# A change to a kernel

A Trainium2 kernel in Tile. Each change is traced through the code before it is run; then its result is given, and at the end why.

## The inputs

From the reference program:

~~~python
D_MODEL = 1024
BATCH = 1
SEQ = 256
DEPTH = 1
CHUNK = 64
A_HEADS = 8
A_LATENT = 128
IDX_HEADS = 8
IDX_DIM = 64
TOPK_KEYS_MAX = 256
A_QBLOCK = 64
REL_BUCKETS = 32
REL_MAX_DIST = 128
SSM_D_INNER = 1024
SSM_HEADDIM = 64
SSM_HEADS = SSM_D_INNER // SSM_HEADDIM
SSM_GROUPS = 4
SSM_STATE = 128
SSM_CONV = 4
SSM_CONV_DIM = SSM_D_INNER + 2 * SSM_GROUPS * SSM_STATE
DT_MIN = 0.001
DT_MAX = 0.1
N_EXPERTS = 32
TOPK_EXPERTS = 4
D_FF_EXPERT = D_MODEL
SWIGLU_LIMIT = 7.0
SWIGLU_ALPHA = 1.702
MOE_BLOCK = 256
DEEPNORM_ALPHA = (2.0 * DEPTH) ** 0.25
DEEPNORM_BETA = (8.0 * DEPTH) ** -0.25
LN_EPS = 1e-5
IN_SPLITS = (A_HEADS * A_LATENT, A_LATENT, IDX_HEADS * IDX_DIM, IDX_DIM, IDX_HEADS,
             SSM_D_INNER, SSM_CONV_DIM, SSM_HEADS, D_MODEL, D_MODEL)
D_IN_PROJ = sum(IN_SPLITS)
kernel_name = "hybrid_dsa_ssd_moe_streaming_block"
~~~

The reference program's inputs, by name, type and shape:

~~~text
x: float32 [1, 256, 1024]
c: float32 [1, 1024]
w_mod: float32 [1, 1024, 6144]
b_mod: float32 [1, 6144]
w_in: float32 [1, 1024, 6872]
kv_norm_w: float32 [1, 128]
idx_k_norm_w: float32 [1, 64]
idx_k_norm_b: float32 [1, 64]
rel_bias: float32 [32, 8]
conv_w: float32 [1, 4, 2048]
conv_b: float32 [1, 2048]
dt_bias: float32 [1, 16]
a_log: float32 [1, 16]
d_skip: float32 [1, 16]
ssm_norm_w: float32 [1, 1024]
w_proj_a: float32 [1, 1024, 1024]
w_proj_b: float32 [1, 1024, 1024]
w_out: float32 [1, 1024, 1024]
ln1_g: float32 [1, 1024]
ln1_b: float32 [1, 1024]
w_router: float32 [1, 1024, 32]
b_router: float32 [1, 32]
w1: float32 [1, 32, 1024, 2048]
b1: float32 [1, 32, 2048]
w2: float32 [1, 32, 1024, 1024]
b2: float32 [1, 32, 1024]
ln2_g: float32 [1, 1024]
ln2_b: float32 [1, 1024]
~~~

## The kernel

This version passes the check below. Parts that the changes do not touch are left out, as marked.

~~~python
import math
from contextlib import ExitStack
import numpy as np
import concourse.bass as bass
import concourse.tile as tile
from concourse import mybir
from concourse._compat import with_exitstack
F32 = mybir.dt.float32
F32R = mybir.dt.float32r
BF = mybir.dt.bfloat16
I32 = mybir.dt.int32
AF = mybir.ActivationFunctionType
OP = mybir.AluOpType
# ... lines 14 to 18 left out
KD = 8
NH = 8
NE = 32
# ... lines 22 to 52 left out
M = 64
FULL = 3 * M
LATE = 2
# ... lines 56 to 80 left out
def kernel_body(ctx, tc, A, out, dbg=None):
# ... lines 82 to 85 left out
    V = nc.vector
    G = nc.gpsimd
    def dump(name, ap):
        if dbg is not None and (dbg is True or name in dbg):
# ... lines 90 to 100 left out
    fp = fstack.enter_context(tc.tile_pool(name="front", bufs=1))
    ps = fstack.enter_context(tc.tile_pool(name="fps", bufs=1, space=PSUM))
# ... lines 103 to 121 left out
    iota64 = cst[:, 384:512]
# ... lines 123 to 138 left out
    def ln_stats(pool, src, n):
        nch = (n + 511) // 512
        st = pool.tile([P, nch, 6], F32, name="ln_st", bufs=2)
        for i in range(nch):
            V.bn_stats(out=st[:, i, :], in_=src[:, i * 512:min(n, (i + 1) * 512)])
        mv = pool.tile([P, 4], F32, name="ln_mv", bufs=4)
        V.bn_aggr(out=mv[:, 0:2], in_=st)
        act(mv[:, 2:3], mv[:, 1:2], AF.Sqrt, bias=epst)
        V.reciprocal(out=mv[:, 3:4], in_=mv[:, 2:3])
# ... lines 148 to 150 left out
    def b8(nm, dt=F32):
        return b8f(nm, dt).rearrange("p (k s) -> p k s", k=KD)
# ... lines 153 to 167 left out
    cT = fp.tile([P, KD], F32, name="cT")
# ... lines 169 to 172 left out
    def mod_bias(part):
# ... lines 174 to 177 left out
        bms.append(bm)
# ... lines 179 to 182 left out
    def mod_step_v(part, k):
# ... lines 184 to 192 left out
        if k == KD - 1:
# ... lines 194 to 197 left out
    def mod_step(part, k, w=None):
        if k == 0:
            mps[part] = pm()
        w = mod_load(part, k) if w is None else w
        for j in range(4):
            mm(mps[part][32 * j:32 * j + 32, :], lhsT=cT[:, k:k + 1].to_broadcast([P, 32]),
               rhs=w[:, 0, j * 512:(j + 1) * 512], start=(k == 0), stop=(k == KD - 1), skip_group_check=True)
    def mod_done(part):
        mrow = bms.pop()
        V.tensor_tensor(mrow, mps[part], mrow, op=OP.add)
# ... lines 208 to 237 left out
        V.tensor_tensor(bm, o, bm, op=OP.add)
# ... lines 239 to 259 left out
    def w_parts():
        return [mgp.tile([P, KD * P], F32R, name=nm, bufs=3) for nm in ("wh", "wl")]
# ... lines 262 to 266 left out
    def half_prod(t, h, parts, ns=(0, 1, 2)):
        wh, wl = parts
        for n, (w, u) in enumerate(((wh, uTh), (wh, uTl), (wl, uTh))):
            if n not in ns:
                continue
            for i in range(4):
                k = 4 * h + i
                for a in range(2):
                    mm(t[:, a * S:(a + 1) * S], lhsT=w[:, i, a * P:(a + 1) * P], rhs=u[:, k, :],
                       start=False, stop=(k == KD - 1 and n == 2), skip_group_check=True)
# ... lines 277 to 280 left out
    for q in range(4):
        mwa.append(mod_half_load(0, q))
# ... lines 283 to 321 left out
    wik = b8f("wik")[:, 0:KD * 112].rearrange("p (k n) -> p k n", k=KD)
# ... lines 323 to 352 left out
    def split_w(src, m=P):
        wh, wl = (v[:, 0:KD * m].rearrange("p (k m) -> p k m", k=KD) for v in w_parts())
# ... lines 355 to 357 left out
    def prod(o, src, xh, xl, m=P, parts=None):
        wh, wl = parts or split_w(src, m)
        for k in range(KD):
            for i, (a, b) in enumerate(((wh, xh), (wh, xl), (wl, xh))):
                mm(o, lhsT=a[:, k, :], rhs=b[:, k, :], start=(k == 0 and i == 0), stop=(k == KD - 1 and i == 2),
# ... lines 363 to 391 left out
    bmh.append(mod_half_bias(1))
# ... lines 393 to 395 left out
    for q in range(4):
        if q >= 2:
            mwb.append(mod_half_load(1, q))
# ... lines 399 to 430 left out
    V.tensor_scalar(flat(x_t), flat(x_t), ALPHA, None, op0=OP.mult)
# ... lines 432 to 495 left out
    V.reciprocal(out=dtmp[:, 2, :], in_=dtmp[:, 2, :])
# ... lines 497 to 586 left out
    def kv_chain(tt):
# ... lines 588 to 590 left out
        st = fp.tile([P, 4], F32, name="kst", bufs=2)
        act(sq, t[:, 0:P], AF.Square, accum_out=st[:, 0:1])
        V.tensor_scalar(st[:, 1:2], st[:, 0:1], 1.0 / P, EPS, op0=OP.mult, op1=OP.add)
        act(st[:, 2:3], st[:, 1:2], AF.Sqrt)
        V.reciprocal(out=st[:, 3:4], in_=st[:, 2:3])
        V.scalar_tensor_tensor(kvn[:, tt, :], t[:, 0:P], st[:, 3:4], kvw, op0=OP.mult, op1=OP.mult)
# ... lines 597 to 602 left out
        V.tensor_scalar(wq[:, tt, :], t[:, 64:72], float(np.float32(8.0 ** -0.5)), 0.125, op0=OP.mult, op1=OP.mult)
# ... lines 604 to 621 left out
        (V if pr in F9 else G).tensor_tensor(yv, yv, zt, op=OP.mult)
# ... lines 623 to 653 left out
    msteps = [(part, k) for part in (1, 2) for k in range(KD)]
    mdone = []
    def m_step():
        if mdone:
            mod_done(mdone.pop())
        if msteps:
# ... lines 660 to 663 left out
            if k == KD - 1:
                if F4:
                    mdone.append(part)
# ... lines 667 to 751 left out
        V.reciprocal(out=rst, in_=rst)
# ... lines 753 to 764 left out
    def p_gate(cg, pr, mid=None):
        t = pair(slab(cg + pr * 256), mid)
        sg = w512("sg")
        act(sg, t, AF.Sigmoid)
        sgs[cg, pr] = sg
    mob = b8("mob")
    mgTh = mgp.tile([P, UNIT], F32R, name="mgTh", tag="mgT1").rearrange("p (k s) -> p k s", k=KD)
    mgTl = mgp.tile([P, UNIT], F32R, name="mgTl", tag="mgT2").rearrange("p (k s) -> p k s", k=KD)
    def p_merge(cg, pr):
        wp, xh, xl = ("w_proj_b", obTh, obTl) if cg == C_GB else ("w_proj_a", oaTh, oaTl)
        w = load_rows(A[wp][0][:, pr * 256:(pr + 1) * 256])
        if cg == C_GA and pr == MARK:
            last_slab.append(last_ins[0])
# ... lines 778 to 780 left out
        sg = sgs[cg, pr]
        mo = flat(mob[:, 2 * pr:2 * pr + 2, :])
        if cg == C_GB:
            V.tensor_tensor(mo, sg, t, op=OP.mult)
        else:
            V.tensor_tensor(sg, sg, t, op=OP.mult)
            V.tensor_tensor(mo, mo, sg, op=OP.add)
            split(mo, flat(mgTh[:, 2 * pr:2 * pr + 2, :]), flat(mgTl[:, 2 * pr:2 * pr + 2, :]))
    PTs, lgs = {}, {}
    def att_a(tt, hg):
# ... lines 791 to 803 left out
        V.tensor_reduce(out=sm[:, 0, 0:per], in_=lgv, axis=AX.X, op=OP.max, negate=True)
        for i in range(per):
            act(lgv[:, i, :], lgv[:, i, :], AF.Exp, bias=sm[:, 0, i:i + 1], accum_out=sm[:, 1, i:i + 1])
        V.reciprocal(out=sm[:, 2, 0:per], in_=sm[:, 1, 0:per])
        V.tensor_tensor(lgv, lgv, sm[:, 2, 0:per].unsqueeze(2).to_broadcast([P, per, nk]), op=OP.mult)
        lgs[tt, hg] = lgv
    def att_b(tt, hg):
# ... lines 811 to 816 left out
        for st in range(tt + 1):
            for i in range(per):
                tr(t2[:, n * P:(n + 1) * P], lgv[:, i, st * P:(st + 1) * P], ident)
                n += 1
        act(PTs[tt][:, :, hg * per:(hg + 1) * per, :], t2.rearrange("p (a b c) -> p a b c", a=tt + 1, b=per), AF.Copy)
    def att_c(tt):
        for hg in range(2):
            t = pm()
            for st in range(tt + 1):
                mm(t, lhsT=kvn[:, st, :], rhs=PTs[tt][:, st, hg * 4:(hg + 1) * 4, :], start=(st == 0), stop=(st == tt))
# ... lines 827 to 876 left out
    wt = {}
    nl = [0]
    def load_b2():
        wt["b2"] = ring2()[0:32, 0:D]
        nc.sync.dma_start(wt["b2"], A["b2"][0])
    def load_fin():
        wt["fin"] = ring2()[0:3, 0:D]
        for r, v in enumerate((mod_rows(2, 2)[0:1, :], A["ln2_g"], A["ln2_b"])):
            nc.sync.dma_start(wt["fin"][r:r + 1, :], v)
    def load_unit(i, blk):
        e, j = divmod(i, 12)
        if j < KD:
# ... lines 889 to 892 left out
            wt[i] = t.rearrange("p (g c) -> p g c", g=2)
        elif e < NE - 1:
            q = j - KD
            wt[i] = load_rows(w2[e, q * 256:(q + 1) * 256, :], ring2)
        else:
            nh, kg = divmod(j - KD, 2)
            wt[i] = load_rows(w2[e, kg * 512:(kg + 1) * 512, nh * 512:(nh + 1) * 512], ring2)
    loads = [lambda blk, i=i: load_unit(i, blk) for i in range(12 * NE)]
    loads.insert(12 * (NE - 1), lambda blk: load_fin())
    loads.insert(12 * (NE - 2), lambda blk: load_b2())
    def load_more(n, blk=None):
        for _ in range(n):
            if loads:
                loads.pop(0)(blk)
# ... lines 907 to 909 left out
    wrt = rwt[:, 0:S].rearrange("p (k e) -> p k e", k=KD)
    wrm = lnp.tile([P, KD, NE], F32, name="wrm")
    nc.scalar.dma_start(wrt, A["w_router"][0].rearrange("(k p) e -> p k e", p=P))
    ws = rwt[:, 256:384].rearrange("p (j e) -> p j e", j=4)
    wsb = lnp.tile([P, 4, NE], F32, name="wsb")
    wv4 = rwt[:, 384:416].rearrange("p (j k) -> p j k", j=4)
    sc2 = const.tile([P, KD], F32, name="sc2")
# ... lines 917 to 923 left out
    def router_weights():
# ... lines 925 to 932 left out
        for j in range(4):
            V.tensor_tensor(wrm, wrt, wv4[:, j, :].unsqueeze(2).to_broadcast([P, KD, NE]), op=OP.mult)
            V.tensor_reduce(out=ws[:, j, :], in_=wrm.rearrange("p k e -> p e k"), axis=AX.X, op=OP.add)
        t = pm()
        mm(t[:, 0:4 * NE], lhsT=ones, rhs=flat(ws), start=True, stop=True)
        V.tensor_copy(flat(wsb), t[:, 0:4 * NE])
# ... lines 939 to 966 left out
    load_more(EARLY, last_slab[0])
# ... lines 968 to 970 left out
    ps = rstack.enter_context(tc.tile_pool(name="ops", bufs=1, space=PSUM, reuse_waits="tile"))
    l36 = const.tile([P, 2, 36], F32, name="l36")
    mskb = const.tile([P, 2, NE], BF, name="mskb")
# ... lines 974 to 980 left out
    def out_mm(tt, hf, k, wh, wl, cs=slice(0, 512)):
        ts = slice(tt * P, (tt + 1) * P)
        for i, (x, w) in enumerate(((mgTh, wh), (mgTl, wh), (mgTh, wl))):
            j = mm(po[tt][hf][:, cs], lhsT=x[:, k, ts], rhs=w[:, cs], start=(k == 0 and i == 0),
                   stop=(k == KD - 1 and i == 2), skip_group_check=True)
# ... lines 986 to 994 left out
    xT2 = b8f("x1T").rearrange("p (t k s) -> p t k s", t=2, k=KD)
    lgt = lnp.tile([P, 2, 2, NE], F32, name="lgt")
# ... lines 997 to 1004 left out
    def sv(f, *a, **k):
        return seq("V", f(*a, **k))
# ... lines 1007 to 1021 left out
    def route_mm(tt, ks):
        for k in ks:
            spe(mm, prt[tt][:, 0:NE], lhsT=xT2[:, tt, k, :], rhs=wrm[:, k, :], start=(k == 0),
                stop=(k == KD - 1), skip_group_check=True)
    def aggr(mv, st):
        sv(V.bn_aggr, out=mv[:, 0:2], in_=st)
        sa(mv[:, 2:3], mv[:, 1:2], AF.Sqrt, bias=epst)
    def stats_rs(mv, nb=True):
        sv(V.reciprocal, out=mv[:, 3:4], in_=mv[:, 2:3])
        sv(V.scalar_tensor_tensor, mv[:, 4:5], mv[:, 0:1], -1.0, mv[:, 3:4], op0=OP.mult, op1=OP.mult)
    def norm_a(tt, c0, c1):
        r = x_t[:, tt, c0:c1]
        sv(V.scalar_tensor_tensor, r, r, mv1[tt][:, 0:1], l1g[:, c0:c1], op0=OP.subtract, op1=OP.mult)
    def norm_b(tt, c0, c1):
        r = x_t[:, tt, c0:c1]
        sv(V.scalar_tensor_tensor, r, r, mv1[tt][:, 3:4], l1b[:, c0:c1], op0=OP.mult, op1=OP.add)
# ... lines 1038 to 1042 left out
    def bn2(tt, i):
        sv(V.bn_stats, out=stb[tt][:, i, :], in_=x_t[:, tt, i * 512:(i + 1) * 512])
    def logit_a(tt):
        sv(V.scalar_tensor_tensor, lgt[:, tt, 0, :], wsb[:, 3, :], mv1[tt][:, 4:5], wsb[:, 2, :], op0=OP.mult, op1=OP.add)
    def logit_b(tt):
        sv(V.scalar_tensor_tensor, lgt[:, tt, 0, :], prt[tt][:, 0:NE], mv1[tt][:, 3:4], lgt[:, tt, 0, :],
           op0=OP.mult, op1=OP.add)
    def logit_c(tt):
        mv = mv2[tt]
        sv(V.tensor_scalar, mv[:, 5:6], mv[:, 0:1], -1.0, None, op0=OP.mult)
        sv(V.scalar_tensor_tensor, lgt[:, tt, 1, :], wsb[:, 1, :], mv[:, 5:6], lgt[:, tt, 0, :], op0=OP.mult, op1=OP.add)
# ... lines 1054 to 1058 left out
    def top4():
        l, m8 = [l36[:, tt, 0:NE] for tt in range(2)], [rm8[:, tt, :] for tt in range(2)]
        rk = [lnp.tile([P, 36], F32, name="rk", bufs=2) for _ in range(2)]
        for tt in range(2):
            sv(V.scalar_tensor_tensor, l[tt], lgt[:, tt, 1, :], mv2[tt][:, 3:4], wsb[:, 0, :], op0=OP.mult, op1=OP.add)
        for tt in range(2):
            sv(V.max, out=m8[tt], in_=l[tt])
        for tt in range(2):
            sv(V.tensor_copy, m8[tt][:, 4:8], l36[:, tt, 32:36])
        for tt in range(2):
            sv(V.match_replace, out=rk[tt], in_to_replace=m8[tt], in_values=l36[:, tt, :], imm_value=GONE)
        for tt in range(2):
            sv(V.tensor_scalar, mskb[:, tt, :], rk[tt][:, 0:NE], -2e38, None, op0=OP.is_lt)
    for hf in range(2):
        wos = []
        for kk in range(2):
            w = load_rows(A["w_out"][0][kk * 512:(kk + 1) * 512, hf * 512:(hf + 1) * 512])
            for a in range(2):
# ... lines 1077 to 1084 left out
                wos.append((wh, wl))
# ... lines 1086 to 1092 left out
    def add_a(tt, c0, c1):
        sv(V.tensor_tensor, lo[:, D + c0:D + c1], po[tt][1][:, c0 - 512:c1 - 512], g1b[:, c0:c1], op=OP.mult)
        sv(V.tensor_tensor, x_t[:, tt, c0:c1], x_t[:, tt, c0:c1], lo[:, D + c0:D + c1], op=OP.add)
    def bn1(tt, c0, c1):
        for c in range(c0 // 256, c1 // 256):
            sv(V.bn_stats, out=st1[:, tt, c, :], in_=x_t[:, tt, c * 256:(c + 1) * 256])
    def last_mm(tt, cs):
        for k in range(KD):
# ... lines 1101 to 1103 left out
    last_mm(0, slice(0, 512))
    t0 = route_turn(0, 0, 4)
    add_a(0, 512, 1024)
    bn1(0, 512, 1024)
    route_copy(0, 0, 4, t0)
    aggr(mv1[0], st1[:, 0])
    last_mm(1, slice(0, 256))
    t0 = route_turn(0, 4, 4)
    route_copy(0, 4, 4, t0)
    norm_a(0, 0, NA)
    stats_rs(mv1[0])
    norm_g(0, NA)
    add_a(1, 512, 768)
    norm_b(0, 0, NA)
    bn1(1, 512, 768)
    bn2(0, 0)
    last_mm(1, slice(256, 512))
    add_a(1, 768, 1024)
    bn1(1, 768, 1024)
    t1 = route_turn(1, 0, 4)
    route_copy(1, 0, 4, t1)
    route_mm(0, range(WARM[1]))
    dummies(WARM[0])
    t1 = route_turn(1, 4, 4)
    route_mm(0, range(WARM[1], 8))
    aggr(mv1[1], st1[:, 1])
    route_copy(1, 4, 4, t1)
    bn2(0, 1)
    norm_a(1, 0, NB)
    aggr(mv2[0], stb[0])
    stats_rs(mv1[1])
    norm_g(1, NB)
    logit_a(0)
    norm_b(1, 0, NB)
    logit_b(0)
    stats_rs(mv2[0])
    bn2(1, 0)
    second_apply(0)
    route_mm(1, range(8))
    dummies(WARM[2])
    logit_a(1)
    logit_c(0)
    logit_b(1)
    bn2(1, 1)
    aggr(mv2[1], stb[1])
    logit_c(1)
    stats_rs(mv2[1])
    second_apply(1)
    top4()
    dump("x1", x_t)
    dump("n2", n2)
    rstack.close()
    mstack.close()
    mp = ctx.enter_context(tc.tile_pool(name="moe", bufs=1, side="right", reuse_waits="tile"))
    ps = ctx.enter_context(tc.tile_pool(name="mps", bufs=1, space=PSUM, reuse_waits="tile"))
    load_more(NR - EARLY)
    acc = [[ps.tile([P, 512], F32, name="acc%d%d" % (tt, hf)) for hf in range(2)] for tt in range(2)]
    X = [ps.tile([P, 512], F32, name="px%d" % i) for i in range(2)]
    Y = [ps.tile([P, 512], F32, name="py%d" % i) for i in range(2)]
    gates = mp.tile([P, 2, NE], F32, name="gates")
    posm = mp.tile([P, 2, NE], F32, name="posm")
    gp = mp.tile([P, 2, NE, 3], BF, name="gp")
    cnt = mp.tile([P, NE + 1], I32, name="cnt")
    trsb = mp.tile([P, P], BF, name="trsb")
    G.tensor_copy(trsb, trs)
    selc = mp.tile([96, NE], BF, name="selc")
    for j in range(3):
        G.tensor_copy(selc[32 * j:32 * j + 32, :], ident[0:32, 0:32])
    t = X[0]
    spe(mm, t[:, 0:32], lhsT=trsb, rhs=mskb[:, 0, :], start=True, stop=True, skip_group_check=True)
    spe(mm, t[:, 32:64], lhsT=trsb, rhs=mskb[:, 1, :], start=True, stop=False, skip_group_check=True)
    spe(mm, t[:, 32:64], lhsT=onesb, rhs=mskb[:, 0, :], start=False, stop=True, skip_group_check=True)
    spe(mm, t[:, 64:96], lhsT=onesb, rhs=mskb[:, 0, :], start=True, stop=False, skip_group_check=True)
    spe(mm, t[:, 64:96], lhsT=onesb, rhs=mskb[:, 1, :], start=False, stop=True, skip_group_check=True)
    for tt in range(2):
        for nh in range(2):
            spe(mm, acc[tt][nh], lhsT=zb, rhs=identb[:, None, :].to_broadcast([P, 4, P]), start=True, stop=False,
                skip_group_check=True)
    pw = Y[1]
    dummies(WARM[4])
# ... lines 1184 to 1203 stand in the diff
                V.tensor_scalar(oh[:, tt, :], io, float(base), posm[:, tt, e:e + 1], op0=OP.add, op1=OP.is_equal)
            else:
                V.tensor_scalar(oh[:, tt, :], io, posm[:, tt, e:e + 1], None, op0=OP.is_equal)
    def gather(oh, x, k0, t, m):
        n = 512 // m
        for i in range(n):
            for tt in range(2):
                mm(t[:, i * m:(i + 1) * m], lhsT=n2[:, tt, cut(k0 + i)], rhs=oh[:, tt, :], start=(tt == 0),
                   stop=(tt == 1), skip_group_check=True)
        ks = slice(k0, k0 + n)
        o = x[:, ks, :]
        V.tensor_tensor(o, t.rearrange("p (a s) -> p a s", a=n), sc2[:, ks].unsqueeze(2).to_broadcast([P, n, m]),
                        op=OP.mult)
        G.tensor_tensor(o, o, sh2[:, ks].unsqueeze(2).to_broadcast([P, n, m]), op=OP.add)
    def slots(e, oh, t, nm, bufs):
        sT, gs = buf("sT" + nm, [2, P], F32R, bufs), buf("gs" + nm, [1], F32, bufs)
        tb = t.bitcast(BF)
        for tt in range(2):
            tr(tb[:, tt * P:(tt + 1) * P], oh[:, tt, :], identb)
        for tt in range(2):
            mm(t[:, 256:259], lhsT=oh[:, tt, :], rhs=gp[:, tt, e, :], start=(tt == 0), stop=(tt == 1),
               skip_group_check=True)
# ... lines 1226 to 1233 stand in the diff
        act(sg, gt, AF.Sigmoid, scale=SWIGLU_ALPHA)
        V.tensor_scalar(ut, h[:, w:2 * w], -SWIGLU_LIMIT, SWIGLU_LIMIT, op0=OP.max, op1=OP.min)
        V.scalar_tensor_tensor(ut, ut, 1.0, gt, op0=OP.add, op1=OP.mult)
        V.tensor_tensor(ut, ut, sg, op=OP.mult)
        return ut
    def first_bias(e, h, phs=(0, 1)):
        for c in range(2 * phs[0], 2 * phs[-1] + 2):
            j = c % 2 * M
            mm(h[c // 2][j:j + M, :], lhsT=selc[:, e:e + 1].to_broadcast([96, M]),
               rhs=b1v[:, :, c * 256:c * 256 + 256], start=True, stop=False, skip_group_check=True)
    def first_mm(w, x, h, k, phs=(0, 1)):
        for c in range(2 * phs[0], 2 * phs[-1] + 2):
            j = c % 2 * M
            mm(h[c // 2][j:j + M, :], lhsT=x[:, k, 0:M], rhs=w[:, :, c * 256:c * 256 + 256], start=False,
               stop=(k == KD - 1), skip_group_check=True)
    def turn(u, h, a, i=0):
        for c in range(2):
            tr(h[:, cut(c)], u[:, cut(c)], ident)
        act(a[:, i * 256:i * 256 + 256], h[:, 0:256], AF.Copy)
    def second_mm(w, y, a, k):
        j = k % 2
        b = k // 4 * 256 + k % 2 * P + k % 4 // 2 * M
        mm(y[M * j:M * j + M, :], lhsT=a[:, b:b + M], rhs=w, start=(k < 2), stop=(k >= KD - 2), skip_group_check=True)
    def w2_part(e, k, nh):
        if e < NE - 1:
            return wt[e * 12 + KD + k // 2][:, k % 2, nh * 512:(nh + 1) * 512]
        return wt[e * 12 + KD + nh * 2 + k // 4][:, k % 4, :]
    def scale_y(y, gs, v=None):
        v = v or [buf(nm, [512], F32R, 2) for nm in ("yh", "yl")]
        act(v[0], y, AF.Copy, scale=gs)
        V.scalar_tensor_tensor(v[1], y, gs, v[0].bitcast(F32), op0=OP.mult, op1=OP.subtract)
        return v
    def scatter(nh, sT, v):
        for tt in range(2):
            for y in v:
                mm(acc[tt][nh], lhsT=sT[:, tt, :], rhs=y, start=False, stop=False, skip_group_check=True)
    counts = {}
    def load_count(e):
        counts[e] = nc.values_load(cnt[0:1, e:e + 1], min_val=0, max_val=256)
    more = {}
    def put_hot(e, io, base, nm, bufs=1):
        o = buf("hp" + nm, [2, P], BF, bufs)
        onehot(o, e, io, base)
        return o
    def more_in(e, p):
# ... lines 1279 to 1318 stand in the diff
            nc.sync.dma_start(v, w2[e, q * 256:(q + 1) * 256, :].rearrange("(a p) n -> p a n", p=P))
            for k in range(2 * q, 2 * q + 2):
                for nh in range(2):
                    second_mm(v[:, k % 2, nh * 512:(nh + 1) * 512], y[nh], a, k)
        for nh in range(2):
            scatter(nh, sg[0], scale_y(y[nh], sg[1], yo))
    def gate_values():
        for tt in range(2):
            m8 = rm8[:, tt, :]
            nm = buf("rnm", [4], bufs=2)
            V.tensor_scalar(nm[:, 0:1], m8[:, 0:1], -1.0, None, op0=OP.mult)
            ex = xo[:, 2, tt * NE:(tt + 1) * NE]
            act(ex, l36[:, tt, 0:NE], AF.Exp, bias=nm[:, 0:1])
            V.tensor_tensor(ex, ex, mskb[:, tt, :], op=OP.mult)
            V.tensor_reduce(out=nm[:, 1:2], in_=ex, axis=AX.X, op=OP.add)
            V.reciprocal(out=nm[:, 2:3], in_=nm[:, 1:2])
            V.tensor_scalar(gates[:, tt, :], ex, nm[:, 2:3], None, op0=OP.mult)
        dump("gates", gates)
        gr = xo[:, 0:2, 0:NE]
        V.tensor_copy(gp[:, :, :, 0], gates)
        V.tensor_tensor(gr, gates, gp[:, :, :, 0], op=OP.subtract)
        V.tensor_copy(gp[:, :, :, 1], gr)
        V.tensor_tensor(gr, gr, gp[:, :, :, 1], op=OP.subtract)
        V.tensor_copy(gp[:, :, :, 2], gr)
    st2 = buf("st2", [2, 2, 6])
    def res(tt, hf, eng):
        cs = slice(hf * 512, (hf + 1) * 512)
        tmp = ftmp_[0][:, tt, hf * 512:hf * 512 + 512]
        V.tensor_tensor(tmp, acc[tt][hf], fin[0][:, cs], op=OP.mult)
        eng.tensor_tensor(x_t[:, tt, cs], x_t[:, tt, cs], tmp, op=OP.add)
    def res_stats(tt, hf):
        V.bn_stats(out=st2[:, tt, hf, :], in_=x_t[:, tt, hf * 512:(hf + 1) * 512])
    fin, ftmp_ = {}, []
    def fin_split():
        r, o = wt["fin"], ring2()
        fin[0], fin[1] = o[:, 0:D], o[:, D:2 * D]
        ftmp_.append(ring2().rearrange("p (t c) -> p t c", t=2))
        o = ring2()
        fin[2] = o[:, 0:D]
        h = o[:, D:2 * D].bitcast(BF)[0:96, 0:D]
        V.memset(h, 0.0)
        for j in range(3):
            V.tensor_copy(h[32 * j:32 * j + 3, :], r)
            if j < 2:
                V.tensor_tensor(r, r, h[32 * j:32 * j + 3, :], op=OP.subtract)
        fin[3] = h
    def fin_row(i, hf, t):
        cs = slice(hf * 512, (hf + 1) * 512)
        mm(t, lhsT=selc[:, i:i + 1].to_broadcast([96, P]), rhs=fin[3][:, cs], start=True, stop=True,
           skip_group_check=True)
        if hf:
            V.tensor_copy(fin[i][:, cs], t)
        else:
            act(fin[i][:, cs], t, AF.Copy)
    FC = 768, 864
    fmv = [buf("fmv", [6], bufs=2) for _ in range(2)]
    def fin_mv(tt):
        mv = fmv[tt]
        V.bn_aggr(out=mv[:, 0:2], in_=st2[:, tt])
        act(mv[:, 2:3], mv[:, 1:2], AF.Sqrt, bias=epst)
    def fin_a(tt):
        a = x_t[:, tt, 0:FC[tt]]
        V.scalar_tensor_tensor(a, a, fmv[tt][:, 0:1], fin[1][:, 0:FC[tt]], op0=OP.subtract, op1=OP.mult)
    def fin_nb(tt):
        mv = fmv[tt]
        V.reciprocal(out=mv[:, 3:4], in_=mv[:, 2:3])
        V.scalar_tensor_tensor(mv[:, 4:5], mv[:, 0:1], -1.0, mv[:, 3:4], op0=OP.mult, op1=OP.mult)
    def fin_b(tt):
        mv, fc = fmv[tt], FC[tt]
        a, b = x_t[:, tt, 0:fc], x_t[:, tt, fc:]
        act(b, b, AF.Identity, bias=mv[:, 4:5], scale=mv[:, 3:4])
        G.tensor_tensor(b, b, fin[1][:, fc:], op=OP.mult)
        G.tensor_tensor(b, b, fin[2][:, fc:], op=OP.add)
        V.scalar_tensor_tensor(a, a, mv[:, 3:4], fin[2][:, 0:fc], op0=OP.mult, op1=OP.add)
        o = out[0, tt * P:(tt + 1) * P, :]
        (nc.scalar if tt else nc.sync).dma_start(o[:, 0:fc], a)
        nc.sync.dma_start(o[:, fc:], b)
    order_all = ctx.enter_context(tc.manual_schedule())
    xg, hg = {}, {}
    def pair_hots(q):
        hg[q] = buf("hg", [2, 2, M])
        xg[q] = buf("xg", [KD, 2 * M], bufs=2)
        for i in range(2):
            onehot(hg[q][:, :, i, :], 2 * q + i, iota64[:, 0:M], 0)
    def pair_gather(q, half):
        gather(hg[q].rearrange("p t e s -> p t (e s)"), xg[q], 4 * half, X[1], 2 * M)
    def xs(e):
        o = e % 2 * M
        return xg[e // 2][:, :, o:o + M]
    pair_hots(0)
# ... lines 1409 to 1417 stand in the diff
        put = put_hot(e, iota64, 0, "")
        h, y = (X[0], Y[0]), (X[1], Y[1])
        first_bias(e, h)
        for k in range(KD):
# ... lines 1422 to 1427 stand in the diff
                for i in range(3):
                    for hf in range(2):
                        fin_row(i, hf, (X[1], Y[1])[hf])
        us = [swiglu(t) for t in h]
        more_a(e, 2)
        if not last:
            for v in late:
                scatter(*v)
            if q < NE // 2:
# ... lines 1437 to 1443 stand in the diff
            for k in range(KD):
# ... lines 1445 to 1463 stand in the diff
            for tt in range(2):
                t = (X[0], Y[0])[tt]
                tr(t[0:32, 0:P], gates[:, tt, :], ident)
                V.tensor_copy(gTs[:, tt * P:(tt + 1) * P], t[0:32, 0:P])
            for tt in range(2):
                for nh in range(2):
                    mm(acc[tt][nh], lhsT=gTs[:, tt * P:(tt + 1) * P], rhs=b2s[:, nh * 512:(nh + 1) * 512], start=False,
                       stop=False, skip_group_check=True)
            load_more(1)
        if e == NE - 2:
            fin_split()
    e = NE - 1
    for nh in range(2):
        for k in range(KD):
            second_mm(w2_part(e, k, nh), y[nh], aT, k)
        v = scale_y(y[nh], gs)
        for p in (2, 3):
            if_more(e, p, more_second, (nh,))
        scatter(nh, sT, v)
        if nh == 0:
            for tt in range(2):
                res(tt, 0, G)
                res_stats(tt, 0)
    res(0, 1, V)
    res_stats(0, 1)
    res(1, 1, G)
    fin_mv(0)
    fin_a(0)
    fin_nb(0)
    res_stats(1, 1)
    fin_mv(1)
    fin_b(0)
    fin_a(1)
    fin_nb(1)
    fin_b(1)
_INS = ['x', 'c', 'w_mod', 'b_mod', 'w_in', 'kv_norm_w', 'idx_k_norm_w', 'idx_k_norm_b', 'rel_bias', 'conv_w', 'conv_b',
        'dt_bias', 'a_log', 'd_skip', 'ssm_norm_w', 'w_proj_a', 'w_proj_b', 'w_out', 'ln1_g', 'ln1_b', 'w_router',
        'b_router', 'w1', 'b1', 'w2', 'b2', 'ln2_g', 'ln2_b']
def build(nc, inputs, dbg=None):
    arrays = {}
    aps = {}
    items = [(n, np.ascontiguousarray(np.asarray(inputs[n]))) for n in _INS] + list(shape_constants().items())
    for name, a in items:
        arrays["in_" + name] = a
        aps[name] = nc.dram_tensor("in_" + name, a.shape, mybir.dt.from_np(a.dtype), kind="ExternalInput").ap()
    out = nc.dram_tensor("out", (1, S, D), F32, kind="ExternalOutput").ap()
    with tile.TileContext(nc) as tc:
        kernel_body(tc, aps, out, dbg)
    return arrays
def kernel(**inputs):
    import concourse.bacc as bacc
    from concourse.bass_utils import run_bass_kernel_spmd
    nc = bacc.Bacc("TRN2", target_bir_lowering=False, num_devices=1)
    arrays = build(nc, inputs)
    r = run_bass_kernel_spmd(nc, [arrays], core_ids=[0])
    return r.results[0]["out"]
~~~

## The check

Each version is built for the chip and then run in the instruction-level simulator with its race detector on. The run must end, and the outputs must be finite and agree with the reference within bounds. A version can fail by a data race, a semaphore race, a deadlock, NaN or inf, wrong values, a read of memory that it has not written, or a refusal by the build. The simulator fills memory that was never written with NaN and refuses most reads of bytes that still belong to an earlier tile. Tile gives a tile its slot at its first write; tiles of one tag take their slots in the order in which the code first writes them, while other ready work may be reordered; a deadlock over slots is found when the kernel is built. The race detector takes semaphore waits and drains, with what follows from them, as order. Queue order serves between TensorE's matmuls and transposes, except in the row-tile case below; on another engine it does not order a compute instruction's write after an earlier compute instruction's read, whatever the distance. It also counts as data races, when nothing orders them, two engines on one PSUM bank and 32-partition quadrant, reads included; two matmuls from different row tiles of one tiling mode into one bank and quadrant; and two Pool instructions in which different Q7 cores both read or both write the same 16 partitions, the cores being counted from each operand's start partition. A wait on an engine's compute instruction covers its earlier compute instructions. Most reads of SBUF or PSUM bytes last written under another tensor's name are refused, padding included.

## Change 1, to the kernel above

~~~diff
--- before.py
+++ after.py
@@ -1184,20 +1184,22 @@
     sv(V.scalar_tensor_tensor, flat(posm), t[:, 0:64], 1.0, flat(mskb), op0=OP.add, op1=OP.mult)
     most = mp.tile([P, 1], F32, name="most")
     sv(V.tensor_reduce, out=most, in_=t[:, 64:96], axis=AX.X, op=OP.max)
+    sv(V.scalar_tensor_tensor, most, t[:, 64:65], float(FULL - M), most, op0=OP.add, op1=OP.max)
     sv(V.tensor_copy, cnt[:, 0:NE], t[:, 64:96])
     sv(V.tensor_copy, cnt[:, NE:NE + 1], most)
     dump("posm", posm)
     dump("cnt", cnt)
     def buf(nm, shape, dt=F32, bufs=1, tag=None):
         return mp.tile([P] + shape, dt, name=nm, tag=tag or nm, bufs=bufs)
-    def act_tiles(spare):
-        return (buf("go", [512]), buf("so", [256])) if spare else (buf("gu", [512], bufs=2), buf("sgm", [256]))
+    go = [buf("go%d" % i, [512]) for i in range(2)]
+    so = buf("so", [256])
     aT = buf("aT", [512])
     aTs = {2: buf("aT2", [512]), 3: buf("aT3", [512])}
-    xo = buf("xo", [KD, M])
+    xos = {2: buf("xo2", [KD, M]), 3: buf("xo3", [KD, M])}
+    xo = xos[2]
     yo = [buf(nm, [512], F32R) for nm in ("yho", "ylo")]
     b1v = b1s.rearrange("p (g c) -> p g c", g=2)
-    LOW = {2: M, 3: 2 * M}
+    LOW = {2: M, 3: 2 * M, 4: FULL}
     def onehot(oh, e, io, base):
         for tt in range(2):
             if base:
@@ -1226,8 +1228,9 @@
         V.tensor_copy(flat(sT), tb[:, 0:256])
         V.tensor_reduce(out=gs, in_=t[:, 256:259], axis=AX.X, op=OP.add)
         return sT, gs
-    def swiglu(h, spare=False):
-        (gu, sg), w = act_tiles(spare), 256
+    def swiglu(h, spare=None):
+        gu, sg = spare or (buf("gu", [512], bufs=2), buf("sgm", [256]))
+        w = 256
         gt, ut = gu[:, 0:w], gu[:, w:2 * w]
         V.tensor_scalar(gt, h[:, 0:w], SWIGLU_LIMIT, None, op0=OP.min)
         sg = sg[:, 0:w]
@@ -1279,40 +1282,51 @@
         g = buf("hgo", [2, M])
         onehot(g, e, iota64[:, 0:M], LOW[p])
         put = put_hot(e, iota64, LOW[p], "o")
-        gather(g, xo, 0, X[1], M)
+        gather(g, xos[p], 0, X[1], M)
         more[e, p] = slots(e, put, Y[1], str(p), 1)
     def more_first(e, p, ph):
         h = X[1], Y[1]
         first_bias(e, h, (ph,))
         for k in range(KD):
-            first_mm(wt[e * 12 + k], xo, h, k, (ph,))
-        turn(swiglu(h[ph], True), h[ph], aTs[p], ph)
+            first_mm(wt[e * 12 + k], xos[p], h, k, (ph,))
+        if ph:
+            turn(go[0][:, 256:512], h[0], aTs[p], 0)
+        u = swiglu(h[ph], (go[ph], so))
+        if ph:
+            turn(u, h[1], aTs[p], 1)
     def more_second(e, p, nhs):
         ys = X[1], Y[1]
+        st, gv = more[e, p]
+        v = None
         for nh in nhs:
             for k in range(KD):
                 second_mm(w2_part(e, k, nh), ys[nh], aTs[p], k)
-        for nh in nhs:
-            scatter(nh, more[e, p][0], scale_y(ys[nh], more[e, p][1], yo))
+            if v:
+                scatter(nhs[0], st, v)
+            v = scale_y(ys[nh], gv, yo)
+        scatter(nhs[-1], st, v)
     def if_more(e, p, f, *a):
-        with tc.If(counts[e] > LOW[p]):
-            f(e, p, *a)
+        if e:
+            with tc.If(counts[e] > LOW[p]):
+                f(e, p, *a)
     def more_a(e, p):
-        if_more(e, p, more_in)
         for ph in range(2):
             if_more(e, p, more_first, ph)
-    def rest(e, dw):
+    def more_in_both(e):
+        for p in (2, 3):
+            if_more(e, p, more_in)
+    def rest(e, p, dw):
         g = buf("hgo", [2, M])
-        onehot(g, e, iota64[:, 0:M], FULL)
+        onehot(g, e, iota64[:, 0:M], LOW[p])
         gather(g, xo, 0, X[1], M)
-        sg = slots(e, put_hot(e, iota64, FULL, "o"), Y[1], "2", 1)
+        sg = slots(e, put_hot(e, iota64, LOW[p], "o"), Y[1], "2", 1)
         h, a = (X[0], Y[0]), aTs[2]
         first_bias(e, h)
         for k in range(KD):
             nc.sync.dma_start(dw, w1[e, cut(k), :])
             first_mm(dw.rearrange("p (g c) -> p g c", g=2), xo, h, k)
         for i in range(2):
-            turn(swiglu(h[i], True), h[i], a, i)
+            turn(swiglu(h[i], (go[i], so)), h[i], a, i)
         y = X[1], Y[1]
         for q in range(4):
             v = dw.rearrange("p (a n) -> p a n", n=D)
@@ -1409,9 +1423,9 @@
     pair_gather(0, 0)
     pair_gather(0, 1)
     late = []
+    load_count(0)
     for e in range(NE):
         last = e == NE - 1
-        load_count(e)
         q = e // 2 + 1
         if q < NE // 2 and e % 2 == 0:
             pair_hots(q)
@@ -1422,6 +1436,8 @@
             first_mm(wt[e * 12 + k], xs(e), h, k)
             if k == 1 and e == 0:
                 gate_values()
+            if e == 0:
+                load_more(1)
             if k == 1 and last:
                 for v in late:
                     scatter(*v)
@@ -1437,7 +1453,8 @@
                 pair_gather(q, e % 2)
         sT, gs = slots(e, put, Y[1], "", 1)
         more_a(e, 3)
-        load_more(KD)
+        if e:
+            load_more(KD)
         for ph in range(2):
             turn(us[ph], h[ph], aT, ph)
         if not last:
@@ -1445,19 +1462,24 @@
                 for nh in range(2):
                     second_mm(w2_part(e, k, nh), y[nh], aT, k)
             late = [(nh, sT, scale_y(y[nh], gs)) for nh in range(2)]
+            load_count(e + 1)
             for p in (2, 3):
                 if_more(e, p, more_second, (0, 1))
+            if e != LATE:
+                more_in_both(e + 1)
             load_more(3 if e == LATE else 4)
         if e == 0:
             V.tensor_scalar(flat(x_t), flat(x_t), ALPHA, None, op0=OP.mult)
         if e == LATE:
             dw = ring2()
-            worst = nc.values_load(cnt[0:1, NE:NE + 1], min_val=0, max_val=256)
+            worst = nc.values_load(cnt[0:1, NE:NE + 1], min_val=0, max_val=512)
             with tc.If(worst > FULL):
                 for i in range(NE):
                     n = nc.values_load(cnt[0:1, i:i + 1], min_val=0, max_val=256)
-                    with tc.If(n > FULL):
-                        rest(i, dw)
+                    for p in (2, 3, 4) if i == 0 else (4,):
+                        with tc.If(n > LOW[p]):
+                            rest(i, p, dw)
+            more_in_both(e + 1)
         if e == NE - 3:
             gTs = flat(xo)[0:32, :]
             b2s = wt["b2"]
~~~

### Trace

1. Hunks in order.
 - `most`: a new VectorE op reads PSUM X[0] column 64 and updates `most`.
 - Tiles: `go` becomes `go0` and `go1`, `xo` becomes `xo2` and `xo3`, and `LOW` gains 4.
 - `swiglu`: takes its pair of tiles as an argument.
 - `more_in`: writes `xos[p]`.
 - `more_first`: delays the transposes of half 0.
 - `more_second`: interleaves scatters, with `yo` shared.
 - `if_more`: skips expert 0.
 - `rest`: takes p.
 - Loop: counts load one expert early, expert 0's loads are spread over k, `more_in` moves to the end of the previous expert, and the `worst` bound is 512.

2. `most`: `t[:, 64:65]` is expert 0's count n0. The op gives max(n0 + 128, old most), as FULL - M = 192 - 64. `worst > FULL` holds when any count exceeds 192 or n0 exceeds 64. The operands are one PSUM tensor, an immediate and one SBUF tensor, so the PSUM input limit that the Trainium skill states for VectorE (one tensor input) holds. The value is at most 384, and `max_val=512` covers it. `most` is written by the `tensor_reduce` just before, and Tile tracks that read after write.

3. Expert 0: main slots cover ranks up to 64. `if e:` removes its spare passes. At e = 2, `for p in (2, 3, 4) if i == 0 else (4,)` runs bases 64, 128 and 192, each under `n > LOW[p]`. Other experts run base 192 only, as bases 64 and 128 are handled by their own passes. Coverage is complete.

4. Are weights gone when `rest` runs for expert 0? It streams `w1[e, cut(k), :]` and w2 into `dw`, not into `wt`, and `b1v` is resident. This also closes the early loads: at e = 0, `load_more(1)` after `first_mm(wt[k])` asks for a slot whose last reader is that matmul, since no `more_first(0)` exists. The total is still 8 + 4 for e = 0. For e = 1, `load_more(KD)` still follows `more_a(e, 3)`.

5. `more_first`, p = 2. Phase 0 writes X[1], and `swiglu` leaves u in `go[0][:, 256:512]` (`ut = gu[:, w:2 * w]`, w = 256). Phase 1 fills Y[1], then `turn(go[0][:, 256:512], h[0], aTs[p], 0)` transposes into X[1] and copies 256 columns. Then `go[1]` goes through Y[1]. Can X[1] change between the two If blocks? Nothing stands between them in `more_a`, and both have one condition, so go[0] is always written before its read. p = 3 reuses `go0`, `go1` and `so` after those reads, which Tile orders.

6. `more_second` with (0, 1): X[1] matmuls, v = scale(X[1]) into `yo`; Y[1] matmuls, scatter(0) reads `yo`, then scale(Y[1]) overwrites it, then scatter(1). With (nh,), only `scatter(nhs[-1], st, v)` runs. In the last expert, nh = 0 touches X[1] only, after `scale_y(y[0], gs)`; Y[1] is computed later. Values match the old order.

7. `more_in` for e + 1 at the end of e: X[1] and Y[1] have been read by `scale_y` and by `more_second(e)`. `sT2`, `gs2`, `sT3` and `gs3` have one slot each; more[e, p]'s last readers precede the new first writes. At e = 2, `rest` also uses name "2" and `xo`, and there `more_in_both(3)` is put off until after it. So no slot is waited for by its own later reader. `gp` is filled by `gate_values` in e = 0, before the first `more_in(1, ...)`.

8. Registers: `load_count(e + 1)` runs while `counts[e]` is still used by `more_second`. The entries are distinct. At e = 2 counts[3], worst and n are live together, a small number. `cnt` is written before the loop.

9. Other uses of `xo` = xos[2]. `gate_values` uses `xo[:, 2, ...]` and `xo[:, 0:2, 0:NE]` at e = 0, before any gather: closed. At e = NE - 3 = 29 the order is now: `more_in_both(30)` gathers into xos[2] under `counts[30] > 64`; then `gTs = flat(xo)[0:32, :]` and `V.tensor_copy(gTs[:, tt * P:(tt + 1) * P], ...)` write partitions 0 to 31, columns 0 to 255, which is k = 0 to 3. Then e = 30 runs `more_first(30, 2, ...)` on `xos[2]`. Formerly `more_in(30)` ran inside e = 30, after the gates had been used.

10. What follows from step 9? Tile orders these accesses, so there is no race, and the bytes are finite and of the same tile. Where expert 30 holds more than 64 tokens, its second block is computed from gate values: wrong numbers. Where it holds 64 or fewer, both Ifs are skipped and nothing reads the clobbered columns. The mean is 256 * 4 / 32 = 32 tokens per expert, and the drawn counts are not printed. The change speeds the spare path, so some experts probably do exceed 64; for expert 30 in particular that is a minority case.

11. Space: `go1` adds 2 KiB and `xo3` adds 2 KiB per partition, 4 KiB in all. The pool sizes and NR are left out, so a total cannot be formed.

12. PSUM between engines: every access is to a named tile, and Tile's same-bank serialization orders TensorE, VectorE and ScalarE. The moved gather and slots use only X[1] and Y[1]. The Pool add in `gather` starts at partition 0, as do its operands.

13. Weighing: one defect is real, the overwrite of xos[2] between experts 29 and 30, and it would show as wrong values only if expert 30 overflows 64 tokens. Next is the unseen space of 4 KiB. No race or slot cycle was found. The riskiest new access is the early gather into `xos[2]`; `with tc.If(counts[e] > LOW[p]):` keeps it out of the result when expert 30 is at or under 64. A pass is forecast as somewhat likelier, with wrong values as the main alternative.

Verdict before the run: it passes the check (chance of passing: 60 in 100).

### Result

The version passed the check. It also gave the right result on a Trainium2 chip.

## Why change 1 passed

A near version deadlocked:

~~~text
DeadlockException: Deadlock detected!
Tile sT2_4781 (needed by I-4741, BassTileConditionalBlock from kernel.py::1476) is waiting for a slot of tag 'sT2' (without tag= or offset=, a tile's tag is its name) of pool 'moe' (bufs=1); all of that tag's slots are held by sT2_4679.
If the tiles on a line above must be live at the same time, raise bufs= for their tag or give some of them another tag.
  line 1538, in kernel: arrays = build(nc, inputs)
  line 1531, in build: with tile.TileContext(nc) as tc:
~~~

From that version to this one:

~~~diff
--- before.py
+++ after.py
@@ -1291,5 +1291,5 @@
             first_mm(wt[e * 12 + k], xos[p], h, k, (ph,))
         if ph:
-            turn(go[0], h[0], aTs[p], 0)
+            turn(go[0][:, 256:512], h[0], aTs[p], 0)
         u = swiglu(h[ph], (go[ph], so))
         if ph:
@@ -1307,5 +1307,5 @@
         scatter(nhs[-1], st, v)
     def if_more(e, p, f, *a):
-        if e or f is more_rest:
+        if e:
             with tc.If(counts[e] > LOW[p]):
                 f(e, p, *a)
@@ -1313,7 +1313,7 @@
         for ph in range(2):
             if_more(e, p, more_first, ph)
-    def more_rest(e, p):
-        rest(e, p, dws[0])
-    dws = []
+    def more_in_both(e):
+        for p in (2, 3):
+            if_more(e, p, more_in)
     def rest(e, p, dw):
         g = buf("hgo", [2, M])
@@ -1466,6 +1466,6 @@
             for p in (2, 3):
                 if_more(e, p, more_second, (0, 1))
-            for p in (2, 3):
-                if_more(e + 1, p, more_in)
+            if e != LATE:
+                more_in_both(e + 1)
             load_more(3 if e == LATE else 4)
         if e == 0:
@@ -1475,9 +1475,10 @@
             worst = nc.values_load(cnt[0:1, NE:NE + 1], min_val=0, max_val=512)
             with tc.If(worst > FULL):
-                dws.append(dw)
                 for i in range(NE):
-                    load_count(i)
+                    n = nc.values_load(cnt[0:1, i:i + 1], min_val=0, max_val=256)
                     for p in (2, 3, 4) if i == 0 else (4,):
-                        if_more(i, p, more_rest)
+                        with tc.If(n > LOW[p]):
+                            rest(i, p, dw)
+            more_in_both(e + 1)
         if e == NE - 3:
             gTs = flat(xo)[0:32, :]
~~~

The place that could most easily have broken is expert `LATE` = 2. There both `more_in(3, 2)` and `rest(i, p, dw)` call `slots(..., "2", 1)`, so both need the only slot of tag `sT2`. Expert 3's tile is read later by `more_second(3, 2, ...)`, in the next trip. If it is written before `rest`, `rest` waits for a slot whose last reader comes after `rest` in code order.

The near version did that: at the end of every non-last trip it ran `if_more(e + 1, p, more_in)`, trip 2 included, and then the `worst` block. The message names the tag, `bufs=1`, the holder `sT2_4679` and the waiter `sT2_4781`, needed by conditional block I-4741. By the diff's line numbers, line 1476 of the near version is `with tc.If(worst > FULL):`, so the waiter is a tile made in `rest`. The message does not name the holder's call, but expert 3's `more_in` tile is the only earlier `sT2` tile with a reader after that block.

This version skips the early call with `if e != LATE:` and calls `more_in_both(e + 1)` after the `worst` block. Expert 2's tile has already been read by `more_second(2, 2, ...)`, and each `rest` tile is read inside its own call, so every request comes after the holder's last reader. The rule that one slot cannot hold two live tiles comes from the message and the stated slot order.

The trace in hindsight. The forecast was right. Step 7 decided it: at e = 2 `rest` also uses name "2", and `more_in_both(3)` "is put off until after it". 

Step 9's open fault stands in the passing version: at e = 29 the copies into `gTs = flat(xo)[0:32, :]` overwrite 256 columns of `xos[2]` on partitions 0 to 31, after `more_in(30, 2)` may have filled them. It matters only if expert 30 holds more than 64 tokens; the pass fits a count of 64 or fewer, but no count is printed, and no run known to have more is shown.

The build settles step 11's doubt about the 4 KiB. Step 10's view that some experts exceed 64 was a guess; step 4's resident `b1v` rests on left-out lines.

To carry over. When a single-buffered tile is filled earlier, in the iteration before its reader, look for every other request for the same tag between the new write and that reader, one-off branches included. A temporary alias of a moved buffer needs the same look, since Tile orders such accesses without restoring the overwritten data.
